# A change to a kernel

A Trainium2 kernel in raw Bass. Each change is traced through the code before it is run; then its result is given, and at the end why.

## The inputs

From the reference program:

~~~python
D_MODEL = 1024
BATCH = 1
SEQ = 256
DEPTH = 1
M_HEADS = 4
M_HEAD_DIM = 128
M_WIDTH = M_HEADS * M_HEAD_DIM
M_CHUNK = 128
CONV_WIDTH = 4
N_HEADS = 8
N_KV_GROUPS = 2
N_REP = N_HEADS // N_KV_GROUPS
N_HEAD_DIM = 64
N_WIDTH = N_HEADS * N_HEAD_DIM
N_KV_WIDTH = N_KV_GROUPS * N_HEAD_DIM
CMP_BLOCK = 32
CMP_STRIDE = 16
CMP_HIDDEN = 2 * N_HEAD_DIM
SEL_BLOCK = 64
SEL_TOPK = 16
WINDOW = 512
NSA_Q_BLOCK = 64
REL_BUCKETS = 32
REL_MAX_DIST = 1024
N_BRANCH = 2
BRANCH_WIDTH = 512
D_FF = -(-8 * D_MODEL // (3 * 256)) * 256
RMS_EPS = 1e-6
BIG = 1e9
IN_SIZES = (M_WIDTH, M_WIDTH, M_WIDTH, M_WIDTH, M_HEADS, M_HEADS,
            N_WIDTH, 6 * N_KV_WIDTH, 3 * N_HEADS, N_BRANCH * D_MODEL)
D_IN_TOTAL = sum(IN_SIZES)
MEM_LEN = 256
EPS = 1e-6
GLA_HEADS = 4
GLA_DK = D_MODEL // 8
GLA_DV = D_MODEL // 4
GLA_GATE_RANK = 16
GLA_GATE_TEMP = 16.0
GLA_CHUNK = 64
DSA_HEADS = 8
DSA_KV_HEADS = 2
DSA_HEAD_DIM = 128
IDX_HEADS = 8
IDX_DIM = 64
IDX_TOPK_MAX = 256
Q_BLOCK = 128
def setup_inputs(seed=0):
    out = dict(first_inputs(seed))
    for name, value in second_inputs(seed + 1).items():
        if name != "x":
            out[name + "_2"] = value
    return out
def setup_inputs(seed=0):
    import zlib
    import numpy as np
    out = dict(_drawn_inputs(seed))
    spreads = {}
    factors = {'g_mlstm_head': 5.229,
     'g_mem_2': 8.0,
     'b_gla_a2_2': 3.368,
     'gla_norm_2': 45.553,
     'dsa_q_norm_2': 38.992,
     'dsa_k_norm_2': 35.07,
     'idx_k_norm_2': 19.335,
     'mem_q_norm_2': 8.0,
     'mem_k_norm_2': 8.0,
     'b_r1_2': 64.0,
     'b_r2_2': 48.096,
     'g_ffn_2': 8.0}
    for name, (base, spread) in spreads.items():
        noise = np.random.default_rng([zlib.crc32(name.encode()), seed]).standard_normal(out[name].shape)
        drawn = base * np.exp(spread * noise) if base else spread * noise
        out[name] = jnp.asarray(drawn.astype(out[name].dtype))
    for name, factor in factors.items():
        out[name] = (out[name] * factor).astype(out[name].dtype)
    return out
~~~

## The kernel

This version passes the check below. Parts that the changes do not touch are left out, as marked.

~~~python
from contextlib import ExitStack
import math
import numpy as np
import concourse.bass as bass
from concourse import mybir
F32 = mybir.dt.float32
F32R = mybir.dt.float32r
ALU = mybir.AluOpType
ACT = mybir.ActivationFunctionType
AX = mybir.AxisListType
P = 128
T = 256
# ... lines 13 to 22 left out
NH, NG, ND = 8, 2, 64
NREP = NH // NG
CMP_BLOCK, CMP_STRIDE = 32, 16
NCMP = (T - CMP_BLOCK) // CMP_STRIDE + 1
CMP_PAIRS = CMP_BLOCK // 2
# ... lines 28 to 37 left out
GH, GK, GV, GRANK, GCHUNK = 4, 128, 256, 16, 64
# ... lines 39 to 49 left out
B_GV = 2 * GH * GK
B_GA = B_GV + 2 * GH * GV
# ... lines 52 to 70 left out
def constants():
# ... lines 72 to 74 left out
    same = (i[:, None] // GCHUNK == i[None, :] // GCHUNK).astype(f)
    after = (i[None, :] > i[:, None]).astype(f)
    t = np.arange(T)
    ends = np.arange(NCMP) * CMP_STRIDE + CMP_BLOCK - 1
    seen = (ends[None, :] <= t[:, None]).astype(f)
    return {
# ... lines 81 to 86 left out
        "c_seen": seen.reshape(TT, P, NCMP).transpose(1, 0, 2).copy(),
# ... lines 88 to 95 left out
    def did(self, *step):
        self.n += 1
        self.plan[step] = self.n
        return self.sem, 1
    def done(self, *step):
        return self.sem, self.plan.get(step, 1)
def program(nc, dram, out, plan):
# ... lines 103 to 114 left out
    ident = sb("ident", [P, P])
# ... lines 116 to 139 left out
    bank = [ctx.enter_context(nc.psum_tensor(f"bank{b}", [P, 512], F32)) for b in range(8)]
    def place(offset, name, shape, dtype=F32):
        with ExitStack() as into:
            if offset:
                sb("before_" + name, [P, offset // 4], into=into)
            return sb(name, shape, dtype, into=into)
# ... lines 146 to 153 left out
        at = 0
# ... lines 155 to 159 left out
        tile, at = ROW[name]
        return cols[:, tile, at + i:at + i + 1]
    KB = 1024
# ... lines 163 to 165 left out
    w_cmp1 = place(8 * KB, "w_cmp1_sb", [P, 2, CMP_PAIRS, P])
    blk = place(24 * KB, "blk", [P, 2, CMP_PAIRS, NG, NCMP])
    cmp_in = place(24 * KB + 3840, "cmp_in", [P, 2, NG, T + 1])
# ... lines 169 to 177 left out
    AT = 36 * KB + 8288
    qk = place(AT, "qk", [P, 8, T])
    sig = place(AT + 8 * KB, "sig", [P, 8, T])
    mixT_lo = place(AT + 8 * KB + 96, "mixT_lo", [P, KT, T], F32R)
    AT += 16 * KB
    v1 = place(AT, "v1", [P, TT, MH, MD + 1])
    AT += 4128
    sig_o = place(AT, "sig_o", [P, TT, M_W])
    oh_rev = place(AT + 4 * KB, "oh_rev", [BUCKETS + 1, REV])
    rev = place(AT + 4 * KB + 1536, "rev", [NH, REV])
    kT = place(AT + 4 * KB, "kT", [P, 2, NG, T])
    v_sw = place(AT + 8 * KB, "v_sw", [P, TT, 2, N_KV])
    mergeT = place(AT + 10 * KB, "mergeT", [P, 16, T])
    pT = place(AT + 18 * KB, "pT", [P, TT, MH, P])
    yy = place(AT + 22 * KB, "yy", [P, TT, MH, P])
# ... lines 193 to 200 stand in the diff
    AT += 37 * KB + 256
    sb("below_first", [P, AT // 4], into=first_ctx)
    def one(name, shape, dtype=F32):
        return sb(name, shape, dtype, into=first_ctx)
    cols_mix = one("cols_mix", [P, KT])
    rel = one("rel", [BUCKETS + 1, NH])
    seen = one("seen", [P, TT, NCMP])
    w_cmp2k = one("w_cmp2k", [P, 2, ND])
    w_cmp2v = one("w_cmp2v", [P, ND])
# ... lines 210 to 229 left out
    hid = one("hid", [P, 2, NG * NCMP])
    kcT = one("kcT", [P, NG * NCMP])
    vc = one("vc", [NCMP, NG, ND])
    lc = one("lc", [P, TT, NH, NCMP])
    ec = one("ec", [P, TT, NH, NCMP])
    mc = one("mc", [P, TT, NH])
    sc = one("sc", [P, TT, NH])
    pcT = sig[0:NCMP, :, :].rearrange("p a b -> p (a b)").rearrange("p (t h q) -> p t h q", t=TT, h=NH)
# ... lines 238 to 253 left out
    EIGHT = [8 * KB + 8448 + 4352 + 8 * KB * i + APART[i] for i in range(11)]
    mem = place(EIGHT[0], "mem", [P, TT, D])
    mkT = place(EIGHT[0], "mkT", [P, 8, T])
    cum = place(EIGHT[0], "cum", [P, GH, T])
    ex = place(EIGHT[0] + 4 * KB, "ex", [P, GH, T])
# ... lines 259 to 270 left out
    ki = place(EIGHT[2], "ki", [P, GH, T])
    ke_tok = place(EIGHT[2] + 4 * KB, "ke_tok", [P, TT, GH, P])
    dk = place(EIGHT[2], "dk", [P, TT, DG * DD])
    dv = place(EIGHT[2] + 2 * KB, "dv", [P, TT, DG * DD])
    gqk = place(EIGHT[3], "gqk", [P, 8, T])
# ... lines 276 to 280 left out
    state01 = place(EIGHT[5], "state01", [P, 2, GH, GV])
# ... lines 282 to 285 left out
    gv = place(EIGHT[7], "gv", [P, TT, GH * GV])
    sq = gv
    o_d_lo = place(EIGHT[7], "o_d_lo", [P, KT, T], F32R)
    gg = place(EIGHT[8], "gg", [P, TT, GH * GV])
    relu = place(EIGHT[8], "relu", [P, IH, T])
    probT2 = place(EIGHT[8], "probT2", [P, TT, 4, P])
    la = place(EIGHT[9], "la", [P, TT, GH * GK])
    lz = place(EIGHT[9] + 4 * KB, "lz", [P, TT, GH * GK])
    att = place(EIGHT[9], "att", [P, TT, GH, P])
    state2 = place(EIGHT[9] + 4 * KB, "state2", [P, GH, GV])
    dqT = place(EIGHT[9], "dqT", [P, 8, T])
    w_a2 = place(EIGHT[10], "w_a2", [GRANK, GH * GK])
    b_a2 = place(EIGHT[10] + 2 * KB, "b_a2", [P, GH * GK])
# ... lines 299 to 324 left out
    state = [state01[:, 0, :, :], state01[:, 1, :, :], state2[:, :, :]]
    sb("below_second", [P, (8 * KB + 8448) // 4], into=second_ctx)
    def two(name, shape, dtype=F32):
# ... lines 328 to 347 left out
    decay = two("decay", [P, GH, T // GCHUNK])
# ... lines 349 to 356 left out
    loads = {n: sem("load_" + n) for n in ("x", "mix", "first", "ident", "const", "rows", "rows2", "broadcast", "rel", "small", "cmp", "broadcast2", "rev", "copies", "strip", "twice", "mem", "second",
# ... lines 358 to 368 left out
    ml_pe, ml_vec, ml_act, ml_pool = (count("mlstm_" + e) for e in ("pe", "vec", "act", "pool"))
    ns_pe, ns_vec, ns_act, ns_pool = (count("nsa_" + e) for e in ("pe", "vec", "act", "pool"))
    mix_pe, mix_vec, mix_act = count("mix_pe"), count("mix_vec"), count("mix_act")
    ff_silu = sem("ff_silu")
    ff_product = sem("ff_product")
    ff_h_hi = sem("ff_h_hi")
    ff_hidden = sem("ff_hidden")
    b2_pe, b2_vec, b2_act, b2_pool = (count("second_" + e) for e in ("pe", "vec", "act", "pool"))
# ... lines 377 to 382 stand in the diff
              ("ffn", None, 0, 3 * (FF // SW) + 1), ("memk2", "w_mem_kv_2", 2 * SW, 1),
              ("memkv", "w_mem_kv_2", 4 * SW, 4), ("iq", "w_in_2", B_IQ, 2), ("mq", "w_in_2", B_MQ, 4), ("gqk", "w_in_2", B_GQ, 4),
              ("gvg", "w_in_2", B_GV, 8), ("dkv", "w_in_2", B_DKV, 2), ("dq", "w_in_2", B_DQ, 4)]
    BRANCHES = [("mem", 2, "w_o_mem_2"), ("gla", 0, "w_o_gla_2"), ("dsa", 1, "w_o_dsa_2")]
    PAIRS = [(b, j) for b in range(3) for j in range(4)]
    EARLY = 5
    def gate_slab(i):
        (name, z, _), j = BRANCHES[PAIRS[i][0]], PAIRS[i][1]
# ... lines 391 to 398 left out
    SLAB, at = {}, 0
# ... lines 400 to 470 left out
    def halves(s):
        return (slice(0, KT // 2), slice(KT // 2, KT)) if s < MOE else (slice(0, KT),)
# ... lines 473 to 495 left out
    def split_lo(vec, name, j=0):
# ... lines 497 to 503 left out
    def product(pe, dst, pairs, start=True, stop=True, **kw):
# ... lines 505 to 569 left out
    def narrow_product(pe, name, dst, parts, operand, n):
        pe.wait_ge(*norm_vec.done("narrow", name))
        for t in range(TT):
            for k in range(KT):
                x_hi, x_lo = (v[:, k, t * P:(t + 1) * P] for v in operand)
                pe.matmul(dst[:, t * 2 * n:(t + 1) * 2 * n], x_hi, parts[:, k, :, :], start=(k == 0), stop=False,
                          skip_group_check=True)
# ... lines 577 to 580 left out
        both = dst[:, 0:TT * 2 * n].rearrange("p (t a n) -> p t a n", t=TT, a=2)
# ... lines 582 to 589 left out
        for part, at, end in ((0, 0, 3 * SW), (1, 3 * SW, D)):
# ... lines 591 to 600 left out
    def norm_scale(vec, name, src, dst=None, meanwhile=None):
# ... lines 602 to 635 left out
        at = T if k and MIX_BANK[k] == MIX_BANK[k - 1] else 0
# ... lines 637 to 643 left out
    def attend(pe, name, logits, values, meanwhile):
        units = units_of(name)
        def put_logits(n):
# ... lines 647 to 652 left out
            ins.then_inc(*b2_pe.did("lg", name, tt, g))
        def put_values(n):
# ... lines 655 to 661 left out
            ins.then_inc(*b2_pe.did("o", name, tt, g))
        put_logits(0)
        meanwhile(-1)
        for n, (tt, g) in enumerate(units):
# ... lines 666 to 671 left out
            for kt in range(2 if name == "mem" else tt + 1):
# ... lines 673 to 675 left out
                ins.then_inc(*b2_pe.did("probT", name, tt, g, kt))
        meanwhile(len(units))
        put_values(len(units) - 1)
    def attend_vec(vec, name, rstd, masked, meanwhile, low):
        units = units_of(name)
        def largest(n):
# ... lines 682 to 684 left out
            if n >= 2:
                vec.wait_ge(*b2_pe.done("probT", name, *units[n - 2], units[n - 2][0] if name != "mem" else 1))
                vec.wait_ge(*b2_act.done("exp", name, *units[n - 2]))
            vec.wait_ge(*b2_pe.done("lg", name, tt, g))
# ... lines 689 to 718 left out
    def attend_act(act, name, rstd, store, meanwhile):
# ... lines 720 to 729 left out
        def put(n):
            act.wait_ge(*b2_pe.done("o", name, *units[n]))
# ... lines 732 to 734 left out
        for n, (tt, g) in enumerate(units):
# ... lines 736 to 740 left out
            for kt in range(2 if name == "mem" else tt + 1):
                act.wait_ge(*b2_pe.done("probT", name, tt, g, kt))
# ... lines 743 to 758 left out
        sums = s_head[name][:, :]
# ... lines 760 to 769 left out
        sums = s_head[name][:, :]
# ... lines 771 to 780 left out
    def units_pe(pe, name, ready, before_last=None):
# ... lines 782 to 788 left out
        def down(e):
# ... lines 790 to 796 left out
            for b in range(4):
                t, c = b // 2, (b % 2) * 512
                ins = product(pe, bank[b][:, :],
                              [([h[:, m, t * P:(t + 1) * P] for h in (h_hi, h_lo)],
                                [w[:, m, c:c + 512] for w in (wh, wl)]) for m in range(2)], e == 0, e == n - 1,
                              skip_group_check=True)
# ... lines 803 to 830 left out
    def units_vec(vec, name, between=None, last=None):
# ... lines 832 to 855 left out
        tile, at = ROW[name]
# ... lines 857 to 895 left out
        tile, at = ROW["b_kv"]
# ... lines 897 to 910 left out
        for dst, name in ((tri, "c_tri"), (mask_after, "c_mask_after"), (mask_before, "c_mask_before")):
# ... lines 912 to 961 left out
    def _(pool):
# ... lines 963 to 1000 left out
        for j in range(2):
            for g in range(NG):
                blocks = spread(cmp_in[:, j, g, 1:], (2, CMP_PAIRS), (CMP_STRIDE, NCMP))
                tile, at = ROW["pe"]
                pe_cols = along(cols[:, tile, at + CMP_PAIRS * j:at + CMP_PAIRS * (j + 1)], NCMP)
                pool.tensor_tensor(blk[:, j, :, g, :], blocks, pe_cols, ALU.add).then_inc(*ns_pool.did("blk", j, g))
# ... lines 1007 to 1029 left out
    def _(act):
        def load(dst, src, name):
            act.dma_start(dst, src).then_inc(loads[name], 16)
        load(ident[:, :], dram["c_ident"], "ident")
# ... lines 1034 to 1063 left out
        for dst, name in ((tri64, "c_tri64"), (causal, "c_causal")):
# ... lines 1065 to 1099 left out
        for j in range(2):
            bias = col("b_kv", j)
            act.activation(cmp_in[0:ND, j, 0, 1:T + 1], half(s, j)[0:ND, :], ACT.Identity, bias=bias[0:ND, :])\
               .then_inc(*in1_act.did("cmp0", j))
            act.activation(cmp_in[ND:P, j, 1, 0:T], half(s, j)[ND:P, :], ACT.Identity, bias=bias[ND:P, :])\
# ... lines 1105 to 1109 left out
        for j in range(2):
            bias = col("b_kv", 2 + j)
            act.activation(kT[0:ND, j, 0, :], half(s, j)[0:ND, :], ACT.Identity, bias=bias[0:ND, :])\
               .then_inc(*in1_act.did("k0", j))
            act.activation(kT[ND:P, j, 1, :], half(s, j)[ND:P, :], ACT.Identity, bias=bias[ND:P, :])\
# ... lines 1115 to 1117 left out
        for dst, src in ((cmp_in[ND:P, :, 0, 0:T], cmp_in[0:ND, :, 0, 1:T + 1]),
                         (cmp_in[0:ND, :, 1, 1:T + 1], cmp_in[ND:P, :, 1, 0:T]),
                         (kT[ND:P, :, 0, :], kT[0:ND, :, 0, :]), (kT[0:ND, :, 1, :], kT[ND:P, :, 1, :])):
            act.dma_start(dst, src).then_inc(loads["twice"], 16)
        for n in range(4):
            silu(n)
        split_hi(act, "kv", 2)
        for n in range(4, 8):
            silu(n)
# ... lines 1127 to 1134 stand in the diff
        act.activation(k_tok[:, :, :], bank[5][:, :].rearrange("p (h d) -> p h d", h=MH),
                       ACT.Copy, scale=MD ** -0.5).then_inc(*ml_act.did("k_tok"))
        split_hi(act, "vo", 2)
        split_hi(act, "vo", 3)
        def pair(b):
            return bank[b][:, 0:2 * (MD + 1)].rearrange("p (h d) -> p h d", h=2)
        for n, b in enumerate((6, 4)):
            act.wait_ge(*ml_pe.done("c1", n))
# ... lines 1143 to 1148 left out
        act.activation(sig_o[:, :, :], sig_o[:, :, :], ACT.Sigmoid).then_inc(*ml_act.did("sig_o"))
# ... lines 1150 to 1157 left out
        act.wait_ge(*ns_vec.done("lc"))
        act.activation(ec[:, :, :, :], lc[:, :, :, :], ACT.Exp).then_inc(*ns_act.did("ec"))
# ... lines 1160 to 1165 left out
        def compressed_turned(*which):
            for n in which:
                act.wait_ge(*ns_pe.done("pcT", n))
                act.activation(pcT[:, n // 2, (n % 2) * 4:(n % 2) * 4 + 4, :],
                               bank[PC_BANK[n]][0:NCMP, :].rearrange("p (h q) -> p h q", h=4),
                               ACT.Copy).then_inc(*ns_act.did("pcT", n))
        def exponents(u):
            K = (u // 4 + 1) * P
            act.wait_ge(*ns_vec.done("mx", u))
            for n in range(NREP):
                act.activation(lg_nsa(u)[:, n, 0:K], lg_nsa(u)[:, n, 0:K], ACT.Exp, bias=mx[:, u % 2, n:n + 1],
                               accum_out=sm[:, u % 2, n:n + 1])\
                   .then_inc(*(ns_act.did("exp", u) if n == NREP - 1 else ns_act.did("exp_", u, n)))
        def turned_p(u):
            for kt in range(u // 4 + 1):
# ... lines 1181 to 1183 left out
                act.activation(aT[:, u % 2, kt, :, :], nsa_turned(u, kt)[:, :].rearrange("p (h q) -> p h q", h=NREP),
                               ACT.Copy).then_inc(*ns_act.did("aT", u, kt))
        def nsa_high(t):
            act.wait_ge(*ns_pe.done("av", 2 * t + 1))
            act.activation(ysT_hi[:, 4:8, t * P:t * P + P], bank[2 + t][:, :].rearrange("p (h q) -> p h q", h=4),
                           ACT.Copy).then_inc(*ns_act.did("yT", t))
# ... lines 1190 to 1219 left out
        def mix_gate(j, z):
            act.activation(gates_of(j, z), gates_of(j, z), ACT.Sigmoid).then_inc(*mix_act.did("gate", j, z))
# ... lines 1222 to 1259 left out
        def tokens_out(name, dst, start, end, first=0):
# ... lines 1261 to 1278 left out
        def gqk_out(start, end):
            for j in range(start, end):
                slab_out(act, "gqk", j)
                for n in range(2):
                    act.activation(gqk[:, 2 * j + n, :], half(SLAB["gqk"] + j, n), ACT.Copy)\
                       .then_inc(*half_read(SLAB["gqk"] + j))
# ... lines 1285 to 1328 left out
        def relu_out(t):
            K = (t + 1) * P
            act.wait_ge(*b2_pe.done("idx", t))
# ... lines 1332 to 1343 left out
        def gqk_out(start, end):
            for j in range(start, end):
                slab_out(act, "gqk", j)
                for n in range(2):
                    act.activation(gqk[:, 2 * j + n, :], half(SLAB["gqk"] + j, n), ACT.Copy)\
                       .then_inc(*half_read(SLAB["gqk"] + j))
# ... lines 1350 to 1364 left out
        def gate_exponents():
            for t in range(TT):
                act.wait_ge(*b2_pe.done("cum", t))
# ... lines 1368 to 1387 left out
        for t in range(TT):
            act.wait_ge(*b2_pe.done("ke_tok", t))
# ... lines 1390 to 1401 left out
        act.wait_ge(*b2_pe.done("o_gla", 1))
# ... lines 1403 to 1522 left out
    def _(vec):
        tt_, ts_, stt_ = vec.tensor_tensor, vec.tensor_scalar, vec.scalar_tensor_tensor
# ... lines 1525 to 1544 left out
        for k in range(KT):
            if k in (0, KT // 2):
                first_low(slice(k, k + KT // 2), k // (KT // 2))
# ... lines 1548 to 1555 left out
        tile, at = ROW["conv"]
# ... lines 1557 to 1627 left out
        for j in range(2):
            slab_out(vec, "nq", j)
            s = SLAB["nq"] + j
            for n in range(2):
                ts_(nqT[:, 2 * j + n, :], half(s, n), col("b_nq", 2 * j + n), ND ** -0.5,
# ... lines 1633 to 1660 left out
                else:
                    src = src[:, :]
                tt_(dst, src, b, ALU.add).then_inc(*tile_read(s, t))
            split_lo(vec, "vo", j)
        vo_out(0)
        vo_out(1)
        for c, b in enumerate((4, 7)):
            vec.wait_ge(*ml_act.done("yy", c))
# ... lines 1669 to 1677 stand in the diff
        vo_out(2)
        vec.wait_ge(*ns_pe.done("hidT"))
        vec.tensor_copy(hid[:, :, :], bank[2][:, 0:2 * NG * NCMP].rearrange("p (j n) -> p j n", j=2))\
           .then_inc(*ns_vec.did("hid"))
        vo_out(3)
        vec.wait_ge(*ns_pe.done("kcT"))
        vec.tensor_copy(kcT[:, :], bank[3][:, 0:NG * NCMP]).then_inc(*ns_vec.did("kcT"))
        vec.tensor_copy(vc[:, :, :], bank[3][0:NCMP, 128:128 + NG * ND].rearrange("p (g d) -> p g d", g=NG))\
           .then_inc(*ns_vec.did("vc"))
        for n, b in enumerate((5, 7)):
            vec.wait_ge(*ml_pe.done("inter", n))
            vec.wait_ge(*ml_act.done("num", 1, n))
            for i in range(2):
                h = 2 * n + i
                stt_(hh[:, 1, h, :], bank[b][:, i * (MD + 1):(i + 1) * (MD + 1)], w_st[:, 1, h:h + 1],
# ... lines 1693 to 1721 left out
        def top(u):
# ... lines 1723 to 1726 left out
            if u >= 2:
                vec.wait_ge(*ns_act.done("exp", u - 2))
            vec.wait_ge(*ns_pe.done("lg", u))
            for odd in range(2):
                for i in range(2):
                    n = 2 * odd + i
                    vec.tensor_tensor_reduce(lg_nsa(u)[:, n, 0:K], bank[4 + odd][:, i * K:(i + 1) * K],
                                             strip[:, g * NREP + 2 * i + odd, T - K:T], 1.0, MARK, ALU.add, ALU.max,
                                             mx[:, u % 2, n:n + 1])\
                       .then_inc(*(ns_vec.did("lg", u) if n == 3 else ns_vec.did("lg_", u, n)))
            vec.wait_ge(*ns_vec.done("lg", u))
            ts_(mx[:, u % 2, :], mx[:, u % 2, :], -1.0, None, ALU.mult).then_inc(*ns_vec.did("mx", u))
# ... lines 1739 to 1741 left out
        for t in range(TT):
            n, at = CMP_SEEN[t], T - (t + 1) * P + CMP_BLOCK - 1
            for odd in range(2):
                tt_(lc[:, t, odd::2, 0:n],
                    bank[6 + odd][:, t * NREP * NCMP:(t + 1) * NREP * NCMP]
                    .rearrange("p (h c) -> p h c", h=NREP)[:, :, 0:n],
                    strip[:, odd::2, at:at + (n - 1) * CMP_STRIDE + 1:CMP_STRIDE], ALU.add)\
                    .then_inc(*ns_vec.did("lc_", t, odd))
        vec.wait_ge(*ns_vec.done("lc_", 1, 1))
        vec.tensor_reduce(mc[:, :, :], lc[:, :, :, :], AX.X, ALU.max).then_inc(*ns_vec.did("mc"))
        vec.wait_ge(*ns_vec.done("mc"))
        flat = lc[:, :, :, :].rearrange("p t h c -> p (t h) c")
        tt_(flat, flat, along(mc[:, :, :].rearrange("p t h -> p (t h)"), NCMP), ALU.subtract)\
            .then_inc(*ns_vec.did("lc"))
        top(0)
        vec.wait_ge(*ns_act.done("ec"))
        vec.wait_ge(loads["cmp"], 16 * 6)
        for t in range(TT):
            tt_(ec[:, t, :, :], ec[:, t, :, :], spread(seen[:, t, :], (0, NH), (1, NCMP)), ALU.mult)\
                .then_inc(*ns_vec.did("ec_", t))
        vec.wait_ge(*ns_vec.done("ec_", 1))
        vec.tensor_reduce(sc[:, :, :], ec[:, :, :, :], AX.X, ALU.add).then_inc(*ns_vec.did("sc"))
        vec.wait_ge(*ns_vec.done("sc"))
        ts_(sc[:, :, :], sc[:, :, :], 1e-30, None, ALU.max).then_inc(*ns_vec.did("sc1"))
        vec.wait_ge(*ns_vec.done("sc1"))
        vec.reciprocal(sc[:, :, :], sc[:, :, :]).then_inc(*ns_vec.did("sc2"))
        vec.wait_ge(*ns_vec.done("sc2"))
        vec.wait_ge(*ns_act.done("gate"))
        gates = nsa_gate[:, :, :].rearrange("p t (h b) -> p t h b", b=3)
        tt_(sc[:, :, :], sc[:, :, :], gates[:, :, :, 0], ALU.mult).then_inc(*ns_vec.did("sc3"))
        vec.wait_ge(*ns_vec.done("sc3"))
        flat = ec[:, :, :, :].rearrange("p t h c -> p (t h) c")
        tt_(flat, flat, along(sc[:, :, :].rearrange("p t h -> p (t h)"), NCMP), ALU.mult)\
            .then_inc(*ns_vec.did("pc"))
# ... lines 1776 to 1780 left out
        def nsa_low(tt):
            vec.wait_ge(*ns_act.done("yT", tt))
            tt_(ysT_lo[:, 4:8, tt * P:tt * P + P], bank[2 + tt][:, :].rearrange("p (h q) -> p h q", h=4),
                ysT_hi[:, 4:8, tt * P:tt * P + P].bitcast(F32), ALU.subtract).then_inc(*ns_vec.did("yT", tt))
        def weigh(u):
# ... lines 1786 to 1788 left out
            vec.wait_ge(*ns_act.done("exp", u))
            vec.reciprocal(sm[:, u % 2, :], sm[:, u % 2, :]).then_inc(*ns_vec.did("rs", u))
            vec.wait_ge(*ns_vec.done("rs", u))
            tt_(sm[:, u % 2, :].rearrange("p (o i) -> p o i", o=2), sm[:, u % 2, :].rearrange("p (o i) -> p o i", o=2),
                gates[:, tt, g * NREP:(g + 1) * NREP, 1 + br].rearrange("p (i o) -> p o i", o=2), ALU.mult)\
                .then_inc(*ns_vec.did("gs", u))
            vec.wait_ge(*ns_vec.done("gs", u))
            tt_(l, l, along(sm[:, u % 2, :], K), ALU.mult).then_inc(*ns_vec.did("p", u))
# ... lines 1797 to 1892 left out
        vec.wait_ge(*b2_pe.done("narrow"))
# ... lines 1894 to 1911 left out
        vec.wait_ge(*b2_pe.done("a_low"))
# ... lines 1913 to 1915 left out
        for t in range(TT):
            vec.wait_ge(*b2_pe.done("la", t))
# ... lines 1918 to 2020 left out
        for t in range(TT):
            vec.wait_ge(*b2_pe.done("att", t))
            stt_(att[:, t, :, :], bank[6 + t][:, :].rearrange("p (h q) -> p h q", h=GH), 3e38,
                 spread(tri64[:, :], (0, GH), (1, P)), ALU.min, ALU.mult).then_inc(*b2_vec.did("att", t))
# ... lines 2025 to 2027 left out
        for n in range(3):
            vec.wait_ge(*b2_pe.done("state", n))
            if n:
                vec.wait_ge(*b2_vec.done("state", n - 1))
            for h in range(GH):
                src = bank[2 + 2 * n + h // 2][:, (h % 2) * GV:(h % 2 + 1) * GV]
                step = b2_vec.did("state", n) if h == GH - 1 else b2_vec.did("state_", n, h)
                if n == 0:
                    vec.tensor_copy(state[n][:, h, :], src).then_inc(*step)
# ... lines 2037 to 2045 left out
        for t in range(TT):
            for h in range(GH):
                stt_(xn[:, t, h * GV:(h + 1) * GV], bank[4 + 2 * t + h // 2][:, (h % 2) * GV:(h % 2 + 1) * GV],
                     s_head["gla"][:, t * GH + h:t * GH + h + 1], gg[:, t, h * GV:(h + 1) * GV], ALU.mult, ALU.mult)\
                    .then_inc(*(b2_vec.did("gated") if t and h == GH - 1 else b2_vec.did("gated_", t, h)))
# ... lines 2051 to 2242 left out
    def _(pe):
        mm_ = pe.matmul
        pe.wait_ge(loads["ident"], 16)
        def columns(tile):
            n = NROWS[tile]
            pe.wait_ge(loads["rows2" if tile else "rows"], 16 * ROW_LOADS[tile])
            pe.transpose(bank[2 + tile][:, 0:n], rows[0:n, tile, :], ident[0:n, 0:n])\
              .then_inc(*setup_pe.did("cols", tile))
        pe.wait_ge(loads["mix"], 16)
        pe.transpose(bank[2][:, 0:KT], rows_mix[:, :], ident[0:KT, 0:KT]).then_inc(*setup_pe.did("cols_mix"))
        for k in range(KT):
            for t in range(TT):
                pe.wait_ge(*(norm_act if k >= KT // 2 else norm_vec).done("scale", "mix", t))
                ins = pe.transpose(mix_turned(k)[:, t * P:(t + 1) * P], xn[:, t, k * P:(k + 1) * P], ident[:, :])
# ... lines 2257 to 2259 left out
        for k in range(KT):
# ... lines 2261 to 2263 left out
            for n in range(2):
                ins = product(pe, half(0, n), [([w[:, k, n * P:(n + 1) * P] for w in w_parts(0)], [v[:, k, :] for v in x_parts])],
                              k + n == 0, k == KT - 1, skip_group_check=True)
# ... lines 2267 to 2270 left out
        for k in range(KT):
            both = small1_parts[:, k:k + 2, :, :].rearrange("p k a n -> p (k a n)")
            for v in x_parts:
                ins = mm_(bank[4][:, 0:T], both, v[:, k, :], start=(k == 0 and v is xT_hi),
# ... lines 2275 to 2277 left out
        mm_(bank[3][0:NH, 0:REV], rel[:, :], oh_rev[:, :], start=True, stop=True).then_inc(*setup_pe.did("rev"))
        pe.wait_ge(*in1_act.done("small_rows"))
        for t in range(TT):
            ins = pe.transpose(bank[4][:, T + t * 2 * NSMALL:T + (t + 1) * 2 * NSMALL], small1_rows[:, t * P:(t + 1) * P],
                               ident[0:2 * NSMALL, 0:2 * NSMALL])
# ... lines 2283 to 2290 left out
        mm_(bank[4][:, 0:8], tri[:, :], lf[:, :, :].rearrange("p t h -> p (t h)"), start=True, stop=True)
        mm_(bank[4][:, 8:16], ones[:, :], lf[:, :, :].rearrange("p t h -> p (t h)"), start=True, stop=True)\
# ... lines 2293 to 2295 left out
        for c in range(TT):
            for h in range(MH):
                ins = mm_(bank[5 + c][:, h * P:(h + 1) * P], spread(cc[:, c, h:h + 1], (0, P)), ident[:, :],
# ... lines 2299 to 2302 left out
        for c in range(TT):
            pe.wait_ge(*ml_vec.done("masked", c))
            for h in range(MH):
                ins = mm_(bank[5 + c][:, h * P:(h + 1) * P], spread(mm[:, c, h:h + 1], (0, P)), ident[:, :],
# ... lines 2307 to 2312 left out
        pe.wait_ge(*ml_vec.done("bc"))
        pe.wait_ge(*ml_vec.done("yy", 1))
        pe.wait_ge(*ml_act.done("silu", 7))
        for c, b in enumerate((4, 7)):
            for h in range(MH):
                ins = mm_(bank[b][:, h * P:(h + 1) * P], qk[:, 4 + h, c * P:(c + 1) * P], qk[:, h, c * P:(c + 1) * P],
                          start=True, stop=True)
            ins.then_inc(*ml_pe.did("st", c))
# ... lines 2321 to 2339 stand in the diff
        mm_(bank[3][:, 0:NG * NCMP], w_cmp2k[:, :, :].rearrange("p a d -> p (a d)"), hid[:, 0, :],
            start=True, stop=True)
        for g in range(NG):
            ins = mm_(bank[3][0:NCMP, 128 + g * ND:128 + (g + 1) * ND], hid[:, 1, g * NCMP:(g + 1) * NCMP],
                      w_cmp2v[:, :], start=True, stop=True)
        ins.then_inc(*ns_pe.did("kcT"))
        pe.wait_ge(*ml_act.done("k_tok"))
        pe.wait_ge(*ml_vec.done("wv"))
        E1 = MD + 1
        for n, b in enumerate((6, 4)):
            for i in range(2):
                ins = mm_(bank[b][:, i * E1:(i + 1) * E1], k_tok[:, 2 * n + i, :], wv[:, 2 * n + i, :],
                          start=True, stop=True)
            ins.then_inc(*ml_pe.did("c1", n))
        for c, banks in enumerate(((5, 7), (6, 4))):
            for n, b in enumerate(banks):
                if c:
                    pe.wait_ge(*ml_act.done("c1", n))
                for i in range(2):
                    h = 2 * n + i
                    ins = mm_(bank[b][:, i * E1:(i + 1) * E1], pT[:, c, h, :], v1[:, c, h, :], start=True, stop=True)
                ins.then_inc(*ml_pe.did("num", c, n))
        for n, b in enumerate((5, 7)):
            pe.wait_ge(*ml_act.done("num", 0, n))
            for i in range(2):
                h = 2 * n + i
                ins = mm_(bank[b][:, i * E1:(i + 1) * E1], qk[:, h, P:T], c1[:, h, :], start=True, stop=True)
# ... lines 2367 to 2371 left out
        for t in range(TT):
            for h in range(NH):
                lo, at = ND * (h % 2), (t * NREP + h // 2) * NCMP
                ins = mm_(bank[6 + h % 2][:, at:at + NCMP], nqT[lo:lo + ND, h // 2, t * P:(t + 1) * P],
                          kcT[lo:lo + ND, (h // NREP) * NCMP:(h // NREP + 1) * NCMP], start=True, stop=True)
# ... lines 2377 to 2379 left out
        for k in range(4):
            for t in range(TT):
                at = (k % 2) * T + t * P
                ins = pe.transpose(bank[2 + k // 2][:, at:at + P], hn[:, t, k, :], ident[:, :])
# ... lines 2384 to 2387 left out
        def compressed_turn(*which):
            pe.wait_ge(*ns_vec.done("pc"))
            for n in which:
                if n == 3:
                    pe.wait_ge(*ml_vec.done("yT", 3))
                if n == 2:
                    pe.wait_ge(*ns_act.done("aT", 1, 0))
                for i in range(4):
                    ins = pe.transpose(bank[PC_BANK[n]][0:NCMP, i * P:(i + 1) * P],
                                       ec[:, n // 2, (n % 2) * 4 + i, :], ident[:, :])
                ins.then_inc(*ns_pe.did("pcT", n))
        def logits(u):
            tt, g, br = u // 4, u // 2 % 2, u % 2
            K = (tt + 1) * P
            if u:
                pe.wait_ge(*ns_vec.done("lg", u - 1))
            for i in range(2):
                for odd in range(2):
                    h = g * NREP + 2 * i + odd
                    ins = mm_(bank[4 + odd][:, i * K:(i + 1) * K],
                              nqT[odd * ND:(odd + 1) * ND, h // 2, tt * P:(tt + 1) * P],
                              kT[odd * ND:(odd + 1) * ND, br, g, 0:K], start=True, stop=True)
            ins.then_inc(*ns_pe.did("lg", u))
        def values(n):
            tt, g = n // 2, n % 2
            pe.wait_ge(*ns_act.done("pcT", 2 * tt + 1))
            pe.wait_ge(*ns_act.done("aT", 2 * n + 1, tt))
            if n == 0:
                pe.wait_ge(*ml_vec.done("yT", 3))
            dst = [bank[2 + tt][odd * ND:(odd + 1) * ND, g * T:(g + 1) * T] for odd in range(2)]
            for odd in range(2):
                mm_(dst[odd], vc[:, g, :], pcT[:, tt, g * NREP + odd:(g + 1) * NREP:2, :], start=True, stop=False)
            for b in range(2):
                for kt in range(tt + 1):
                    for odd in range(2):
                        ins = mm_(dst[odd], v_sw[:, kt, b, g * ND:(g + 1) * ND],
# ... lines 2424 to 2435 left out
        def covered_branch(n):
            s = SLAB["branch"] + 2
            if n == 0:
                slab_in(pe, s)
                pe.wait_ge(*ns_vec.done("yT", 0))
# ... lines 2441 to 2444 left out
        def turn_p(u):
            pe.wait_ge(*ns_vec.done("p", u))
            for kt in range(u // 4 + 1):
                if u < 2:
                    pe.wait_ge(*ns_act.done("pcT", 1 - u))
                elif u == 3:
                    pe.wait_ge(*ns_act.done("pcT", 2))
                elif u <= 4:
                    pe.wait_ge(*ns_act.done("aT", u - 2 + kt, 0))
                else:
                    pe.wait_ge(*ns_act.done("aT", u - 1, kt))
                for i in range(NREP):
                    ins = pe.transpose(nsa_turned(u, kt)[:, i * P:(i + 1) * P], lg_nsa(u)[:, i, kt * P:(kt + 1) * P],
                                       ident[:, :])
# ... lines 2459 to 2482 left out
        pe.wait_ge(*ns_vec.done("lg", 7))
# ... lines 2484 to 2489 left out
        pe.wait_ge(*ns_vec.done("yT", 1))
# ... lines 2491 to 2518 left out
        narrow_product(pe, "small2", bank[2], small2_parts, x_parts, NSMALL2).then_inc(*b2_pe.did("narrow"))
        slabs(pe, "mq", slab_wide, x_parts, 0, 1)
        pe.wait_ge(*b2_vec.done("narrow"))
        for t in range(TT):
            ins = pe.transpose(bank[3][0:GRANK, t * P:(t + 1) * P], narrow[:, t, 0:GRANK], ident[:, :])
        ins.then_inc(*b2_pe.did("a_low"))
# ... lines 2525 to 2530 left out
        for t in range(TT):
            mm_(bank[6 + t][:, :], a_low[:, t * P:(t + 1) * P], w_a2[:, :], start=True, stop=True)\
                .then_inc(*b2_pe.did("la", t))
        slabs(pe, "mq", slab_wide, x_parts, 2, 3)
        def index(t):
# ... lines 2536 to 2538 left out
            for h in range(IH):
                lo, i = (h % 2) * IDIM, h // 2
                ins = mm_(bank[2 + h % 2 + 2 * (i // 2)][:, (i % 2) * T:(i % 2) * T + K],
                          iqT[lo:lo + IDIM, h // 2, t * P:(t + 1) * P], ikT[lo:lo + IDIM, 0:K],
                          start=True, stop=True)
            ins.then_inc(*b2_pe.did("idx", t))
# ... lines 2545 to 2548 left out
        slabs(pe, "gqk", slab_rows, x_parts, 0, 1)
        index(1)
        slabs(pe, "gqk", slab_rows, x_parts, 1, 3)
# ... lines 2552 to 2555 left out
        slabs(pe, "gqk", slab_rows, x_parts, 3, 4)
        pe.wait_ge(*norm_act.done("gain", "mq", 7))
        evicted(pe, SLAB["memkv"] + 3)
        def cumulate():
            pe.wait_ge(*b2_vec.done("la"))
            for t in range(TT):
                for h in range(GH):
                    ins = mm_(bank[4 + t][:, h * P:(h + 1) * P], la[:, t, h * GK:(h + 1) * GK], tri64[:, :],
                              start=True, stop=True)
                ins.then_inc(*b2_pe.did("cum", t))
# ... lines 2566 to 2582 left out
        for t in range(TT):
            for h in range(GH):
                ins = mm_(bank[6 + t][:, h * P:(h + 1) * P], ki[:, h, t * P:(t + 1) * P],
                          gqk[:, h, t * P:(t + 1) * P], start=True, stop=True)
            ins.then_inc(*b2_pe.did("att", t))
# ... lines 2588 to 2590 left out
        for t in range(TT):
            for h in range(GH):
                ins = pe.transpose(bank[4 + t][:, h * P:(h + 1) * P], gqk[:, GH + h, t * P:(t + 1) * P], ident[:, :])
            ins.then_inc(*b2_pe.did("ke_tok", t))
        slabs(pe, "gvg", slab_wide, x_parts, 7, 8)
        pe.wait_ge(*b2_act.done("ke_tok", 1))
        pe.wait_ge(*b2_vec.done("att", 1))
        pe.wait_ge(*b2_vec.done("o", "mem", 1, 0))
        evicted(pe, SLAB["gvg"] + 7)
        for n in range(3):
            lo = (n % 2) * GCHUNK
            for h in range(GH):
                ins = mm_(bank[2 + 2 * n + h // 2][:, (h % 2) * GV:(h % 2 + 1) * GV],
                          ke_tok[lo:lo + GCHUNK, n // 2, h, :], gv[lo:lo + GCHUNK, n // 2, h * GV:(h + 1) * GV],
                          start=True, stop=True)
# ... lines 2606 to 2622 stand in the diff
        slabs(pe, "dq", slab_wide, x_parts, 2, 4)
        def gate(i):
            slabs(pe, gate_slab(i)[0], slab_rows, x_parts, 0, 1)
        def branch_slab(i):
            slabs(pe, o_slab(i)[0], slab_rows, ((o_m_hi, o_m_lo), (o_g_hi, o_g_lo), (o_d_hi, o_d_lo))[PAIRS[i][0]], 0, 1)
        gate(0)
        pe.wait_ge(*norm_vec.done("low", "gla", 7))
        turn(pe, "dk", dk, 2, norm_vec.done("scaled", "dk"))
# ... lines 2631 to 2660 left out
        def raw_turn(j):
            evicted(pe, SLAB["out2"] + j)
            for k in (2 * j, 2 * j + 1):
                for t in range(TT):
                    at = (k % 2) * T + t * P
                    ins = pe.transpose(bank[4 + j][:, at:at + P], x[:, t, k * P:(k + 1) * P], ident[:, :])
            ins.then_inc(*moe_pe.did("turn", j))
        def router(k):
            pe.wait_ge(*(moe_act.done("xT", k) if k < KT - 2 else moe_vec.done("xT", k)))
            for t in range(TT):
                ins = mm_(bank[2 + t][:, 0:R_], xT_raw[:, k, t * P:(t + 1) * P], small3[:, k, :], start=(k == 0),
# ... lines 2672 to 2692 left out
        mm_(bank[3][:, 0:4], tri_r[:, :], one0, start=True, stop=True)
        mm_(bank[3][:, 4:8], tri_r[:, :], one1, start=True, stop=False, skip_group_check=True)
        mm_(bank[3][:, 4:8], ones_r[:, :], one0, start=False, stop=True, skip_group_check=True)
        mm_(bank[3][:, 8:12], ones_r[:, :], one0, start=True, stop=False, skip_group_check=True)
        mm_(bank[3][:, 8:12], ones_r[:, :], one1, start=False, stop=True, skip_group_check=True)\
            .then_inc(*moe_pe.did("rank"))
        pe.wait_ge(*moe_vec.done("x_lo", D))
        def gathered(k, t):
            for v in (x_hi, x_lo):
                ins = mm_(bank[GATHER_BANK[k]][:, :], v[:, t, k * P:(k + 1) * P],
# ... lines 2703 to 2717 left out
        for k in range(KT):
            for t in range(TT):
                ins = mm_(bank[6 + k // 4][:, (k % 4) * P:(k % 4 + 1) * P], x[:, t, k * P:(k + 1) * P],
                          onehot[:, t, NGRP, :].bitcast(F32), start=(t == 0), stop=(t == TT - 1), skip_group_check=True)
# ... lines 2722 to 2733 left out
        def turn_hidden(u):
            pe.wait_ge(*moe_vec.done("h", u))
            pe.wait_ge(*(moe_vec.done("h_lo", u - 1) if u else moe_vec.done("gather", 4)))
            for m in range(2):
                ins = pe.transpose(bank[2][:, m * P:(m + 1) * P], hidden[u % 2][:, m * P:(m + 1) * P], ident[:, :])
            ins.then_inc(*moe_pe.did("turned", u))
        def tile_down(u):
# ... lines 2741 to 2748 left out
            for c in range(2):
                ins = product(pe, bank[4 + 2 * (g % 2) + c][:, :],
                              [([v[:, m, :] for v in turned_h[u % 2]], [v[:, m, c * 512:(c + 1) * 512] for v in w])
                               for m in range(2)], e == 0, e == PERG - 1, skip_group_check=True)
# ... lines 2753 to 2755 left out
        def scatter_overflow():
            for c in range(2):
                for t in range(TT):
# ... lines 2759 to 2761 left out
                    for n, v in enumerate(xgo):
                        ins = mm_(dst, onehotT[:, t * P:(t + 1) * P], v[:, 4 * c:4 * c + 4, :], start=(n == 0), stop=(n == 1))
                    ins.then_inc(*moe_pe.did("scatter", t, c))
        for u in range(NU):
            pe.wait_ge(*(moe_vec.done("h", u - 2) if u >= 2 else moe_vec.done("gather", 4 if u else 3)))
            tile_product("first", u)
            if u == 0:
                pe.wait_ge(*moe_vec.done("weigh_r"))
                for g in range(NT):
                    for t in range(TT):
                        ins = mm_(bank[3][:, 16 + g * NT:16 + (g + 1) * NT], onehot[:, t, g, :].bitcast(F32),
# ... lines 2773 to 2806 left out
~~~

## The check

Each version is built for the chip and then run in the instruction-level simulator with its race detector on. The run must end, and the outputs must be finite and agree with the reference within bounds. A version can fail by a data race, a semaphore race, a deadlock, NaN or inf, wrong values, a read of memory that it has not written, or a refusal by the build. The simulator fills memory that was never written with NaN and refuses most reads of bytes that still belong to an earlier tile.

## Change 1, to the kernel above

~~~diff
--- before.py
+++ after.py
@@ -193,8 +193,8 @@
     b_vo = place(AT + 26 * KB, "b_vo", [P, 2 * M_W])
     ysT_hi = place(AT + 26 * KB + 64, "ysT_hi", [P, KT, T], F32R)
     NSMALL = 8 + 3 * NH
-    hid_s = place(AT + 30 * KB, "hid_s", [NG * NCMP, 2, P])
-    hid_t = place(AT + 31 * KB, "hid_t", [NG * NCMP, 2, P])
+    hid_s = place(AT + 30 * KB, "hid_s", [P, P])
+    hid_t = place(AT + 31 * KB, "hid_t", [P, P])
     small1 = place(AT + 34 * KB, "small1", [P, KT, NSMALL])
     small1_parts = place(AT + 35 * KB, "small1_parts", [P, KT + 1, 2, NSMALL], F32R)
     small1_rows = small1[0:2 * NSMALL, :, :].rearrange("p k n -> p (k n)")
@@ -377,6 +377,8 @@
     moe_pe, moe_vec, moe_act, moe_pool = (count("moe_" + e) for e in ("pe", "vec", "act", "pool"))
     FILL = {0: 3, 2: 4, 4: 5, 5: 6, 6: 7}
     PC_BANK = (7, 6, 7, 3)
+    def compressed(j):
+        return slice(j * ND, j * ND + NG * NCMP)
     STREAM = [("qk", "w_in", C_MQ, 4), ("nq", "w_in", C_NQ, 2), ("kv", "w_in", C_KV, 3),
               ("vo", "w_in", C_MV, 4), ("merge", "w_in", C_MERGE, 8),
               ("branch", "w_branch", 0, 4), ("out", "w_out", 0, 4), ("memk", "w_mem_kv_2", 0, 2),
@@ -1127,8 +1129,9 @@
         split_hi(act, "vo", 0)
         split_hi(act, "vo", 1)
         act.wait_ge(*ns_pe.done("hid"))
-        act.activation(hid_s[:, :, :], bank[3][0:NG * NCMP, 0:2 * P].rearrange("p (j n) -> p j n", j=2),
-                       ACT.Sigmoid).then_inc(*ns_act.did("hid_s"))
+        for j in range(2):
+            act.activation(hid_s[compressed(j), :], bank[3][compressed(j), 0:P], ACT.Sigmoid)\
+               .then_inc(*ns_act.did("hid_s", j))
         act.wait_ge(*in1_vec.done("gate_in"))
         act.activation(nsa_gate[:, :, :], gate_in[:, :, 8:32], ACT.Sigmoid).then_inc(*ns_act.did("gate"))
         act.wait_ge(*ml_pe.done("k_tok"))
@@ -1669,9 +1672,10 @@
             vec.wait_ge(*ml_pe.done("st", c))
             stt_(pT[:, c, :, :], yy[:, c, :, :], MD ** -0.5, bank[b][:, :].rearrange("p (h j) -> p h j", h=MH),
                  ALU.mult, ALU.mult).then_inc(*ml_vec.did("pT", c))
-        vec.wait_ge(*ns_act.done("hid_s"))
-        tt_(hid_t[:, :, :], hid_s[:, :, :], bank[3][0:NG * NCMP, 0:2 * P].rearrange("p (j n) -> p j n", j=2), ALU.mult)\
-            .then_inc(*ns_vec.did("hid_t"))
+        for j in range(2):
+            vec.wait_ge(*ns_act.done("hid_s", j))
+            tt_(hid_t[compressed(j), :], hid_s[compressed(j), :], bank[3][compressed(j), 0:P], ALU.mult)\
+                .then_inc(*ns_vec.did("hid_t", j))
         vec.wait_ge(*ml_act.done("w_st"))
         evicted(vec, SLAB["vo"] + 1)
         tt_(wv[:, :, :], v1[:, 0, :, :], along(w_st[:, 0, :], MD + 1), ALU.mult).then_inc(*ml_vec.did("wv"))
@@ -2321,19 +2325,19 @@
         pe.wait_ge(loads["cmp"], 16 * 6)
         pe.wait_ge(*ns_pool.done("blk", 1, 1))
         pe.wait_ge(*setup_vec.done("cols", 1))
-        for j in range(2):
-            for n in range(CMP_PAIRS):
-                ins = mm_(bank[3][0:NG * NCMP, j * P:(j + 1) * P], blk[:, j, n, :, :].rearrange("p g c -> p (g c)"),
+        for n in range(CMP_PAIRS):
+            for j in range(2):
+                ins = mm_(bank[3][compressed(j), 0:P], blk[:, j, n, :, :].rearrange("p g c -> p (g c)"),
                           w_cmp1[:, j, n, :], start=(n == 0), stop=(n == CMP_PAIRS - 1))
         ins.then_inc(*ns_pe.did("hid"))
         for h in range(MH):
             ins = pe.transpose(bank[5][:, h * P:(h + 1) * P], qk[:, 4 + h, 0:P], ident[:, :])
         ins.then_inc(*ml_pe.did("k_tok"))
         slabs(pe, "vo", slab_wide, x_parts, 2, 3)
-        pe.wait_ge(*ns_vec.done("hid_t"))
+        pe.wait_ge(*ns_vec.done("hid_t", 1))
         for j in range(2):
-            ins = pe.transpose(bank[2][:, j * NG * NCMP:(j + 1) * NG * NCMP], hid_t[:, j, :],
-                               ident[0:NG * NCMP, 0:NG * NCMP])
+            ins = pe.transpose(bank[2][:, j * NG * NCMP:(j + 1) * NG * NCMP], hid_t[compressed(j), :],
+                               ident[compressed(j), compressed(j)])
         ins.then_inc(*ns_pe.did("hidT"))
         slabs(pe, "vo", slab_wide, x_parts, 3, 4)
         pe.wait_ge(*ns_vec.done("hid"))
@@ -2606,17 +2610,19 @@
             ins.then_inc(*b2_pe.did("state", n))
         slabs(pe, "dkv", slab_tokens, x_parts, 0, 1)
         pe.wait_ge(*b2_vec.done("state", 2))
+        def o_gla(t, h):
+            return bank[4 + 2 * t + h // 2][:, (h % 2) * GV:(h % 2 + 1) * GV]
         for t in range(TT):
             for h in range(GH):
-                dst = bank[4 + 2 * t + h // 2][:, (h % 2) * GV:(h % 2 + 1) * GV]
-                mm_(dst, att[:, t, h, :], gv[:, t, h * GV:(h + 1) * GV], start=True, stop=False,
+                mm_(o_gla(t, h), att[:, t, h, :], gv[:, t, h * GV:(h + 1) * GV], start=(h % 2 == 0), stop=False,
                     skip_group_check=True)
-                for c in range(2):
-                    n = 2 * t + c
-                    if n:
-                        ins = mm_(dst[c * GCHUNK:(c + 1) * GCHUNK, :], gqk[:, h, n * GCHUNK:(n + 1) * GCHUNK],
-                                  state[n - 1][:, h, :], start=False, stop=(c == 1), skip_group_check=True)
-            ins.then_inc(*b2_pe.did("o_gla", t))
+        for chunks in ((1, 2), (3,)):
+            for h in range(GH):
+                for n in chunks:
+                    t, c = n // 2, n % 2
+                    ins = mm_(o_gla(t, h)[c * GCHUNK:(c + 1) * GCHUNK, :], gqk[:, h, n * GCHUNK:(n + 1) * GCHUNK],
+                              state[n - 1][:, h, :], start=False, stop=(n != 2), skip_group_check=True)
+        ins.then_inc(*b2_pe.did("o_gla", 1))
         slabs(pe, "dkv", slab_tokens, x_parts, 1, 2)
         slabs(pe, "dq", slab_wide, x_parts, 0, 2)
         turn(pe, "gla", xn, 8, b2_vec.done("gated"))
~~~

### Trace

1. Hunks in the diff's order.
 - `hid_s`, `hid_t` go from `[30, 2, 128]` to `[128, 128]` at AT+30 KB and AT+31 KB.
 - `compressed(j)` is new.
 - The ScalarE sigmoid becomes two instructions with steps `("hid_s", j)`.
 - The VectorE product becomes two, with steps `("hid_t", j)`.
 - The PE "hid" loop swaps n and j and puts j on partitions of bank 3. The two transposes into bank 2 read `hid_t[compressed(j), :]` and `ident[compressed(j), compressed(j)]`.
 - The `o_gla` products in banks 4 to 7 are reordered; `start` becomes `h % 2 == 0`; step `("o_gla", 0)` disappears.

2. Sizes. NCMP = (256-32)//16+1 = 15, so NG*NCMP = 30. `compressed(0)` is 0:30 and `compressed(1)` is 64:94. Each buffer shrinks from 1024 to 512 bytes per partition, so `hid_s` spans 30 KB to 30.5 KB and `hid_t` 31 KB to 31.5 KB. `b_vo` is 4 KB from AT+26 KB and ends exactly at 30 KB. `ysT_hi` (26 KB+64 to 34 KB+64) overlaps both, as before, now on partitions 64:94 too. Its halves are written from mLSTM and NSA results that PE writes to PSUM after `hidT` in its stream; `nsa_high` waits on `av`, far later. The printed `hn` transposes also follow the kcT products, which wait for `hid`, so `hid_t` has been read by then. No space fault.

3. The "hid" products. n=0: j=0 writes bank 3 [0:30, 0:128], start; j=1 writes [64:94, 0:128], start. n=7: both accumulate. n=15: both stop, and the last `ins` is j=1. Does the second start wipe the first group's bits? The zero region is the bank times the written quadrants: quadrant 0 for j=0, quadrant 2 for j=1. The Trainium skill's PSUM page calls groups in different quadrants of one bank independent. Output starts at 0 and 64 are legal column tiles, both use all 128 rows, and column tiles may share a bank on disjoint partitions. Two open groups without `skip_group_check` also stand in `values`, where `dst[0]` and `dst[1]` (partition halves of one bank) both take `start=True, stop=False`. The values come out right.

4. Completion of "hid". One increment sits on the j=1, n=15 matmul; matmuls complete in program order, so it covers j=0.

5. ScalarE and VectorE on bank 3. ScalarE reads [0:30], increments `hid_s 0`, then reads [64:94]. VectorE waits `hid_s 0` and reads bank 3 [0:30], possibly while ScalarE reads [64:94]. Is this a bank collision? Quadrant 0 against quadrant 2 of one bank: measured clean. For j=1, VectorE waits for `hid_s 1`, so the same quadrant is never shared. The operands all start at one partition (0 or 64), one PSUM input each, one SBUF input, so neither the PSUM input limit nor the two-quadrant hang applies. `hid_t` is written on exactly 0:30 and 64:94, the slices later read, so nothing unwritten is read.

6. Semaphores. `did("hid_s", j)` and `did("hid_t", j)` each add a step to one engine's count; waits take their numbers from the plan. PE waits `ns_vec.done("hid_t", 1)`, which follows `hid_t 0` on that queue. No printed wait names the old bare steps. Bank 3 is next written by the kcT products after `ns_vec.done("hid")`, later on VectorE than both products.

7. The two transposes, issued back to back:
 `pe.transpose(bank[2][:, j*30:(j+1)*30], hid_t[compressed(j), :], ident[compressed(j), compressed(j)])`.
 j=0: K = 30 rows at partitions 0:30, M = 128, output bank 2, all 128 partitions, columns 0:30. j=1: K = 30 rows at partitions 64:94, output bank 2, all 128 partitions, columns 30:60. `ident[64:94, 64:94]` is a diagonal block, so it is an identity, and both operands start at partition 64: legal shapes. Values in order would be right, since the columns are disjoint and the second clear removes only bits.

8. Do those two run at once into one bank? Before, both read partitions 0:30, one row tile. Now the row start of the operands sets the row tile: (0, 0) for j=0 and (64, 0) for j=1. The TensorE page says that matmuls on distinct row groups run concurrently, starting about 4 ns apart. The PSUM page says different row tiles cannot access one PSUM bank at the same time, that the chip does not restrict it, and that two TensorE writes from different row tiles of one tiling mode into one bank and quadrant raise `PSUM_COLLISION` at 4 or more fp32 columns. Here there are 30 columns, all four quadrants of bank 2, on both sides. What orders them? The only wait, on `hid_t 1`, stands before the loop; only the last has an increment; nothing sits between. In-order start and end on the queue does not keep the writes apart.

9. Does other code do the same? `lc` logits use `bank[6 + h % 2]` with `lo = ND * (h % 2)`: rows 0:64 go to bank 6, rows 64:128 to bank 7, although 240 columns would fit one bank. `logits(u)` uses `bank[4 + odd]`, `index` `bank[2 + h % 2 + ...]`, and the `state` products alternate `lo` over banks 2+2n. Every printed pair of differing row tiles within one loop has separate banks; the new transposes are the exception. Nothing printed closes the suspicion: it is an unordered pair of writes to bank 2.

10. The `o_gla` hunk. Bank 4+2t+h//2 holds heads h even (columns 0:256) and h odd (256:512). h=0: start clears the bank in all quadrants and writes 0:256. h=1: no start, bits of 256:512 clear, so it overwrites. h=2 and 3 do likewise in the next bank. Then h=0: n=1 adds into t=0 partitions 64:128 from `state[0]`; n=2 adds into t=1 partitions 0:64 from `state[1]`. Last: n=3, h=3, t=1, 64:128, `state[2]`. No start occurs after a partial sum, and the same terms are added as before. All use K = 128, so there is one row tile; neighbouring n=1 and n=2 use different banks anyway.

11. The increment of `o_gla 1` sits on n=3, h=3, the last of all, and so covers t=0. The printed reader, `act.wait_ge(*b2_pe.done("o_gla", 1))`, still has its step. A wait on `("o_gla", 0)` would fall back to 1, but none is printed; 1403 to 1522 are left out. `att`, `gv` and `state` are covered by `b2_vec.done("state", 2)` and earlier waits.

12. Weighing. Arithmetic, counts, space and written bits hold in every hunk. The one place that stays open is step 8: two adjacent transposes from row tiles 0 and 64 into bank 2 with nothing ordering them, a PSUM bank conflict. The forecast is that the race detector reports it; the remaining doubt is whether the simulator treats PE writes from two row tiles as concurrent.

Verdict before the run: it fails with a data race (chance of passing: 37 in 100).

### Result

The version failed with a data race.

~~~text
PsumBankConflict: PSUM bank conflict (core 0): PE WRITE(bank2) and the earlier PE WRITE(bank2) both use PSUM bank 2, partitions 0-31, and nothing orders them: the earlier instruction is PE instruction #605 and engine PE is only synchronized with PE instructions through #576. PSUM collision: two Tensor Engine matmuls from different row tiles (stationary operands at SBUF partitions 0 and 64, tiling mode 32x128) write the same PSUM bank quadrant (partitions 0-127 and 0-127) without ordering. The PE array runs different row tiles of one tiling mode concurrently; on trn2 this is NRT error 1004 (PSUM_COLLISION) at 4 or more fp32 columns per matmul and silently wrong sums at 1-2 columns.
Prior Instruction I-4744 :  PE Matmult wait:S[nsa_vec]>=2 out=[dt.float32@bank2_set:[[512, 128], [1, 30]]] in=[dt.float32@ident_set:[[128, 30], [1, 30]], dt.float32@hid_t_set:[[128, 30], [1, 128]]] start_tensor_calc=True stop_tensor_calc=True is_transpose=True tile_size=(32, 128) tile_position=(0, 0) 
Current Instruction I-4745 :  PE Matmult out=[dt.float32@bank2_set+30:[[512, 128], [1, 30]]] in=[dt.float32@ident_set+8256:[[128, 30], [1, 30]], dt.float32@hid_t_set+8192:[[128, 30], [1, 128]]] start_tensor_calc=True stop_tensor_calc=True is_transpose=True tile_size=(32, 128) tile_position=(64, 0)  update:S[nsa_pe]++1
~~~

## Trying a fix

Step 8 found it: I-4744 reads `hid_t` from partition 0 and I-4745 from partition 64, row tiles (0, 0) and (64, 0), both writing bank 2 with no increment between. The second must wait for the first; the other printed row-tile pairs within one loop use separate banks.

~~~diff
--- before.py
+++ after.py
@@ -2337,7 +2337,9 @@
         pe.wait_ge(*ns_vec.done("hid_t", 1))
         for j in range(2):
+            if j:
+                pe.wait_ge(*ns_pe.done("hidT_"))
             ins = pe.transpose(bank[2][:, j * NG * NCMP:(j + 1) * NG * NCMP], hid_t[compressed(j), :],
                                ident[compressed(j), compressed(j)])
-        ins.then_inc(*ns_pe.did("hidT"))
+            ins.then_inc(*(ns_pe.did("hidT") if j else ns_pe.did("hidT_")))
         slabs(pe, "vo", slab_wide, x_parts, 3, 4)
         pe.wait_ge(*ns_vec.done("hid"))
~~~

The j=0 transpose now increments `ns_pe` on completion, and PE waits for that step before j=1, so the two writes to bank 2 are ordered. The extra count is taken up by the plan; the increment precedes the wait on PE, so it cannot deadlock. Bank, columns and space stay the same. What remains is a fault hidden later, most likely a left-out reader of `("o_gla", 0)`; the trace found none printed, so passing is likely. Chance of passing: 88 in 100.

The patched version passed the check.

The run confirms that one increment and one wait on `ns_pe` between the two transposes remove the reported conflict; the patched version was not run on a chip. This cures the fault, because the j=0 write has completed before j=1 starts. It gives up the overlap of this pair. Giving j=1 another bank, as `logits` does for its row tiles, would keep that overlap but needs the copy into `hid` split and a bank that is free at that point. No run tested the `o_gla` hunk alone.

## Why change 1 failed

The deciding rule is on the Trainium skill's PSUM page: different row tiles may not write one PSUM bank at the same time, the chip does not prevent it, and software must order them. Before change 1 both transposes read `hid_t` from partition 0, so they shared one row tile, and queue order was enough.

A chip would be harmed too: the same page gives error 1004 at 4 or more columns, and there are 30.

The trace in hindsight. The forecast before the run was right. Step 8 decided it, with step 9's comparison against `lc`, `logits`, `index` and `state`, and both hold. Step 6's statement about the next write to bank 3 rests on slab code that is left out, and step 11's view of further `o_gla` waits rests on left-out lines. The result settles the doubt of step 12: the simulator does treat PE writes from two row tiles as concurrent. The patched version keeps the column-tile products and the reordered `o_gla`, so the reasoning on them in steps 3 and 10 stands in the simulator.

To carry over. When a change moves a matmul or transpose operand to other partitions, check whether neighbouring TensorE instructions now sit in different row tiles and still write one PSUM bank with no wait between them for the earlier write's completion; disjoint columns do not help.
